# A change to a kernel

A Trainium2 kernel in Tile. Each change is traced through the code before it is run; then its result is given, and at the end why.

## The inputs

From the reference program:

~~~python
D_MODEL = 1024
BATCH = 1
SEQ = 512
DEPTH = 1
NSA_HEADS = 8
NSA_KV_GROUPS = 2
NSA_HEAD_DIM = 64
CMP_LEN = 32
CMP_STRIDE = 16
CMP_HIDDEN = 256
SEL_BLOCK = 64
SEL_TOPK = 16
WINDOW = 512
MLA_HEADS = 8
MLA_NOPE = 64
MLA_ROPE = 32
MLA_V = 64
MLA_Q_RANK = 384
MLA_KV_RANK = 256
ROPE_THETA = 10000.0
D_FF = 4 * D_MODEL
Q_BLOCK = 128
EPS = 1e-6
FORCE_BONUS = 1000.0
NSA_HG = NSA_HEADS // NSA_KV_GROUPS
NSA_Q_DIM = NSA_HEADS * NSA_HEAD_DIM
NSA_KV_DIM = NSA_KV_GROUPS * NSA_HEAD_DIM
IN_SPLITS = (NSA_Q_DIM, NSA_KV_DIM, NSA_KV_DIM, NSA_KV_DIM, NSA_KV_DIM, NSA_KV_DIM, NSA_KV_DIM,
             3 * NSA_HEADS, MLA_Q_RANK, MLA_KV_RANK, MLA_ROPE, D_MODEL, D_MODEL)
IN_DIM = sum(IN_SPLITS)
MIX_WIDTH = D_MODEL
M_HEADS = 4
M_HEAD_DIM = (MIX_WIDTH // 2) // M_HEADS
M_WIDTH = M_HEADS * M_HEAD_DIM
CONV_WIDTH = 4
CHUNK = 64
D_HEADS = 4
D_HEAD_DIM = (MIX_WIDTH // 2) // (2 * D_HEADS)
D_WIDTH = D_HEADS * 2 * D_HEAD_DIM
P_HEADS = 8
N_KEYS = 128
P_TOPK = 16
def setup_inputs(seed=0):
    out = dict(first_inputs(seed))
    for name, value in second_inputs(seed + 1).items():
        if name != "x":
            out[name + "_2"] = value
    return out
def setup_inputs(seed=0):
    import zlib
    import numpy as np
    out = dict(_drawn_inputs(seed))
    spreads = {}
    factors = {'b_ada': 3.286,
     'g_mix': 4.855,
     'pe_ck': 8.0,
     'w_ck1': 2.669,
     'pe_cv': 6.224,
     'g_cq': 8.0,
     'g_ckv': 8.0,
     'ada_b_2': 3.416,
     'norm1_g_2': 8.0,
     'conv_b_2': 25.184,
     'mlstm_norm_g_2': 8.0,
     'lambda_q1_2': 3.866,
     'lambda_k1_2': 3.61,
     'lambda_q2_2': 4.738,
     'lambda_k2_2': 4.072,
     'diff_norm_g_2': 8.0,
     'norm2_g_2': 8.0,
     'peer_w_query_2': 3.432,
     'peer_sub_keys_2': 3.425,
     'peer_u_2': 3.867,
     'peer_v_2': 3.453,
     'final_g_2': 8.416}
    for name, (base, spread) in spreads.items():
        noise = np.random.default_rng([zlib.crc32(name.encode()), seed]).standard_normal(out[name].shape)
        drawn = base * np.exp(spread * noise) if base else spread * noise
        out[name] = __import__('jax').numpy.asarray(drawn.astype(out[name].dtype))
    for name, factor in factors.items():
        out[name] = (out[name] * factor).astype(out[name].dtype)
    return out
~~~

## The kernel

This version passes the check below. Parts that the changes do not touch are left out, as marked.

~~~python
import math
from contextlib import ExitStack
import numpy as np
import concourse.bacc as bacc
import concourse.bass as bass
import concourse.tile as tile
from concourse import mybir
from concourse.bass_utils import run_bass_kernel_spmd
FT = mybir.dt.float32
FR = mybir.dt.float32r
BF = mybir.dt.bfloat16
I32 = mybir.dt.int32
U32 = mybir.dt.uint32
AF = mybir.ActivationFunctionType
OP = mybir.AluOpType
# ... lines 16 to 19 left out
D = 1024
KD = D // 128
NT = S // 128
# ... lines 23 to 34 left out
def host_constants():
# ... lines 36 to 39 left out
    kk = np.arange(512) - 384
# ... lines 41 to 48 left out
    c["qtab"] = np.concatenate([np.ones((64, S), f), cc, ss], 0).astype(f)
# ... lines 50 to 87 left out
V1 = [("b_ada", 48), ("c", 8), ("g_mix", 8), ("g_mlp", 8), ("g_final", 8), ("g_cq", 3), ("g_ckv", 2),
      ("pe_ck", 16), ("pe_cv", 16)]
V2 = [("ada_b_2", 48), ("c_2", 8), ("norm1_g_2", 8), ("norm2_g_2", 8), ("conv_w_2", 32), ("conv_b_2", 8), ("mlstm_norm_g_2", 4),
      ("diff_norm_g_2", 1)]
class K:
    def __init__(self, tc, A, offs, tap):
        self.tc, self.nc, self.A, self.offs, self.tap = tc, tc.nc, A, offs, tap
        self.es = ExitStack()
        self.n = 0
    def pool(self, name, bufs=1, side=None, space=None, es=None):
# ... lines 98 to 105 left out
    def base(self):
# ... lines 107 to 110 left out
        self.wraw = self.pool("wraw", 2, es=self.w_es)
        self.wsp = self.pool("wsp", 4, es=self.w_es)
        self.ada_es = ExitStack()
        self.adap = self.pool("ada", 1, es=self.ada_es)
        self.psum_es = None
        self.psum("ps1", mm=3, sc=2, tp=2, av=1)
# ... lines 117 to 119 left out
        self.ones = self.const.tile([128, 128], FT, name="ones")
        nc.gpsimd.memset(self.ones, 1.0)
        self.eps = self.const.tile([128, 1], FT, name="eps")
        nc.gpsimd.memset(self.eps, EPS)
# ... lines 124 to 128 left out
        self.ps = self.pool(name, 1, space=PSUM, es=self.psum_es)
        self.banks = banks
    def bank(self, tag="mm"):
        return self.ps.tile([128, 512], FT, name=tag, tag=tag, bufs=self.banks[tag])
# ... lines 133 to 136 left out
    def vecs(self, spec, name):
        nc = self.nc
        n = sum(k for _, k in spec)
        rows = self.wraw.tile([128, 8, 256], FT, name="wraw", tag="wraw").rearrange("p a b -> p (a b)")[:, :128]
        if n < 128:
            nc.gpsimd.memset(rows, 0.0)
        nc.scalar.dma_start(rows[:n, :], self.A[name])
        o, where = 0, {}
        for v, k in spec:
            where[v] = o
            o += k
        ps = self.bank("tp")
        nc.tensor.transpose(ps[:, :128], rows, self.ident)
        cols = self.const.tile([128, 128], FT, name=name + "c")
        nc.scalar.copy(cols, ps[:, :128])
        return {v: cols[:, where[v]:where[v] + k] for v, k in spec}
# ... lines 153 to 177 left out
        t = self.wraw.tile([128, 8, 256], FT, name="wraw", tag="wraw")
# ... lines 179 to 190 left out
    def projT(self, unit, rhs, tag="mm", order=None):
        ps = self.bank(tag)
# ... lines 193 to 198 left out
    def proj_fresh(self, units, rhs, order=FRESH, last=True, pss=None, fresh=False):
        fresh = fresh or pss is None
        pss = pss or [self.bank("mm") for _ in units]
        for k in order:
            for u, ps in zip(units, pss):
                self.mm3(ps[:u[0].shape[2], :], (u[0][:, k, :], u[1][:, k, :]), (rhs[0][:, k, :], rhs[1][:, k, :]),
                         fresh and k == order[0], last and k == order[-1])
        return pss
    def warm(self, func, after):
        self.nc.scalar.activation(self.junk1, after, func, scale=0.0)
    def ada(self, w, bias, ccol, mod, parts, pool=None, bufs=3):
        nc = self.nc
        pool = pool or self.adap
        for p in parts:
            acc = pool.tile([128, 512], FT, name="adacc", tag="adacc", bufs=1 if bufs < 4 else 2)
            for k in range(KD):
                t = pool.tile([128, 512], FT, name="adraw", tag="adraw", bufs=bufs)
                nc.sync.dma_start(t, w[k * 128:(k + 1) * 128, p * 512:(p + 1) * 512])
                if k == 0:
                    nc.vector.tensor_scalar(acc, t, ccol[:, 0:1], None, op0=OP.mult)
                else:
                    nc.vector.scalar_tensor_tensor(acc, t, ccol[:, k:k + 1], acc, op0=OP.mult, op1=OP.add)
                if k < KD - 1:
                    yield
            ps = self.bank("tp")
            for m in range(4):
                nc.tensor.transpose(ps[:, m * 128:(m + 1) * 128], acc[:, m * 128:(m + 1) * 128], self.ident)
            sl = slice(p * 4, p * 4 + 4)
            nc.vector.tensor_reduce(mod[:, sl], ps.rearrange("p (m n) -> p m n", m=4), AX, OP.add)
            nc.vector.tensor_tensor(mod[:, sl], mod[:, sl], bias[:, sl], OP.add)
            yield
    def run(self, gen, n=1):
        for _ in range(n):
            if next(gen, 0) == 0:
                return
    def acol(self, sc, g, name, ks=(0, KD)):
# ... lines 235 to 238 left out
    def square(self, x, pool, scale=None, tag="sq", bufs=2):
        sq = pool.tile([128, 512], FT, name="sq", tag=tag, bufs=bufs)[:, :x.shape[1]]
        kw = {} if scale is None else {"scale": scale}
        self.nc.scalar.activation(sq, x, AF.Square, **kw)
        return sq
    def sq_add(self, acc, x, pool, first, **kw):
        if first:
            s = kw.get("scale")
            self.nc.scalar.activation(acc, x, AF.Square, **({} if s is None else {"scale": s}))
            return
        sq = self.square(x, pool, **kw)
        self.nc.vector.tensor_tensor(acc, acc, sq, OP.add)
    def colsum(self, *accs, tag="sc", ts=(0, NT), n=128):
        nc = self.nc
        ps = self.bank(tag)
        for t in range(*ts):
            for i, acc in enumerate(accs):
                nc.tensor.matmul(ps[:, t * 128:t * 128 + n], acc[:, t * 128:(t + 1) * 128], self.ones[:, :n],
                                 start=i == 0, stop=i == len(accs) - 1)
        return ps.rearrange("p (t n) -> p t n", t=NT)[:, slice(*ts), 0]
    def rsq(self, s, n, pool, name):
        nc = self.nc
        r = pool.tile([128, s.shape[1]], FT, name=name)
        nc.scalar.activation(r, s, AF.Sqrt, bias=self.eps, scale=1.0 / n)
        nc.vector.reciprocal(r, r)
        return r
    def bcast(self, r, tag="sc"):
        ps = self.bank(tag)
        n = r.shape[1]
        for t in range(n):
            self.nc.tensor.matmul(ps[:, t * 128:(t + 1) * 128], r[:, t:t + 1].to_broadcast([128, 128]), self.ident,
                                  start=True, stop=True)
        return ps[:, :n * 128]
    def norm_mod(self, x, a, sh, rb, hT, pool, ts=(0, NT), ks=range(KD)):
        nc = self.nc
        sl = slice(ts[0] * 128, ts[1] * 128)
        n = sl.stop - sl.start
        for k in ks:
            t = pool.tile([128, n], FT, name="hn", tag="hn", bufs=3)
            nc.vector.scalar_tensor_tensor(t, x[:, k, sl], a[:, k:k + 1], rb, op0=OP.mult, op1=OP.mult)
            hi, lo = hT[0][:, k, sl], hT[1][:, k, sl]
            if k % 2 == 0:
                nc.scalar.activation(hi, t, AF.Identity, bias=sh[:, k:k + 1])
                nc.vector.scalar_tensor_tensor(lo, t, sh[:, k:k + 1], hi, op0=OP.add, op1=OP.subtract)
            else:
                h = pool.tile([128, n], FT, name="hf", tag="hf", bufs=2)
                nc.scalar.activation(h, t, AF.Identity, bias=sh[:, k:k + 1])
# ... lines 286 to 292 left out
    def turn(self, tail, rhs, evac, sums, root, norm, first, hT):
# ... lines 294 to 296 left out
        for i, u in tail:
            ps = self.bank("mm")
            self.part(ps, u, rhs, ks, sl[0], True, True)
            evac(i, ps, 0)
        for n, (i, u) in enumerate(tail):
            ps = self.bank("mm")
# ... lines 303 to 314 left out
        pss = [self.bank("mm" if n < 2 else "av") for n in range(len(first))]
        order = self.FRESH
        for n, k in enumerate(order):
            for u, ps in zip(units, pss):
# ... lines 319 to 325 left out
        for u, ps in zip(units[2:], pss[2:]):
            self.part(ps, u, hT, order, sl[0], True, True)
        for n, k in enumerate(order):
            for u, ps in zip(units, pss):
                self.part(ps, u, hT, [k], sl[1], n == 0, n == KD - 1)
        return pss
def softmax_head(kk, pool, q, k, rows, T, bias, scale, sums):
    nc = kk.nc
    n = (T + 1) * 128
    sc = kk.bank("sc")
    for i, (a, b) in enumerate(((0, 0), (0, 1), (1, 0))):
        nc.tensor.matmul(sc[:, :n], q[a][rows, T * 128:(T + 1) * 128], k[b][rows, :n], start=i == 0, stop=i == 2)
    P = pool.tile([128, S], FT, name="P", tag="P", bufs=PB)
    nm = pool.tile([128, 1], FT, name="nm", tag="nm", bufs=6)
    nc.vector.tensor_tensor_reduce(P[:, :n], sc[:, :n], bias[:, 384 - T * 128:512], -scale, 3e38,
                                   OP.add, OP.min, nm)
    nc.scalar.activation(P[:, :n], P[:, :n], AF.Exp, bias=nm, scale=-1.0, accum_out=sums)
    return P
def stack_q(nc, q, ps, rows, scale):
    other = slice(64 - rows.start, 128 - rows.start)
    nc.scalar.activation(q[rows, :], ps[rows, :], AF.Copy, scale=scale)
    nc.vector.scalar_tensor_tensor(q[other, :], ps[rows, :], scale, q[rows, :], op0=OP.mult, op1=OP.subtract)
def stack_k(nc, t, ps, rows):
    for o in (0, 64):
        nc.scalar.copy(t[0][o:o + 64, :], ps[rows, :])
    for o in (0, 64):
        nc.vector.tensor_tensor(t[1][o:o + 64, :], ps[rows, :], t[0][rows, :], OP.subtract)
def transposed(kk, pool, P, T, eng):
    nc = kk.nc
    n = (T + 1) * 128
    tp = kk.bank("tp")
    for b in range(T + 1):
        nc.tensor.transpose(tp[:, b * 128:(b + 1) * 128], P[:, b * 128:(b + 1) * 128], kk.ident)
    Pt = pool.tile([128, S], FT, name="Pt", tag="Pt", bufs=3)
    if eng == "act":
        nc.scalar.copy(Pt[:, :n], tp[:, :n])
    else:
        nc.vector.tensor_copy(Pt[:, :n], tp[:, :n])
    return Pt
def out_T(kk, o, oT, T, pool):
    nc = kk.nc
    tp = kk.bank("tp")
    for c in range(4):
        nc.tensor.transpose(tp[:, c * 128:(c + 1) * 128], o[:, c * 128:(c + 1) * 128], kk.ident)
    v = tp.rearrange("p (c n) -> p c n", c=4)
    kk.split_to(oT[0][:, :, T * 128:(T + 1) * 128], oT[1][:, :, T * 128:(T + 1) * 128], v)
def block1(kk, stop=None):
# ... lines 373 to 379 stand in the diff
        nc.sync.dma_start(t, A[which])
        return {n: t[:, o:o + w] for n, (o, w) in kk.offs[which].items()}
    h = kk.h = tuple(kk.hp.tile([128, KD, S], FR, name="h" + n) for n in "hl")
    win = A["w_in"]
    with ExitStack() as es:
        xp = kk.pool("xp", 1, es=es, side="right")
        xT = xp.tile([128, KD, S], FT, name="xT")
        man = tc.manual_schedule()
        man.__enter__()
# ... lines 389 to 399 stand in the diff
            if k % 2 == 0:
                raws["t"] = kk.wraw.tile([128, 8, 256], FT, name="wraw", tag="wraw")
            raws[k] = raws["t"].rearrange("p a b -> p (a b)")[:, k % 2 * 768:k % 2 * 768 + 768]
            nc.sync.dma_start(raws[k], wide[k * 128:k * 128 + 128, :])
        us = {}
        rest = [xp.tile([128, KD, 256], FR, name="rest" + n) for n in "hl"]
        def w_split(k):
            if k % 2 == 0:
                us["t"] = [kk.wsp.tile([128, 8, 128], FR, name="w" + n, tag="w" + n).rearrange("p a b -> p (a b)")
                           for n in "hl"]
            u = [t[:, k % 2 * 512:k % 2 * 512 + 512] for t in us["t"]]
            r = [t[:, k, :] for t in rest]
            nc.scalar.copy(u[0], raws[k][:, :512])
            nc.scalar.copy(r[0], raws[k][:, 512:])
            nc.gpsimd.tensor_tensor(u[1], raws[k][:, :512], u[0], OP.subtract)
# ... lines 415 to 502 stand in the diff
    np_es = ExitStack()
    npool = kk.pool("nsa", 1, es=np_es, side="right")
    cp_es = ExitStack()
    cp = kk.pool("cmp", 1, es=cp_es)
    xj = {}
    for i, nm in enumerate("kv"):
        x = xj[nm] = cp.tile([128, 16, 96], FT, name="xj" + nm)
        nc.gpsimd.memset(x, 0.0)
        for g in range(2):
            t = cp.tile([128, S], FT, name=f"kk{nm}{g}", tag="kk", bufs=2)
            nc.gpsimd.memset(t[64:128, S - 32:S], 0.0)
            nc.scalar.copy(t[0:64, :], pss[i][g * 64:g * 64 + 64, :])
            nc.vector.tensor_copy(t[64:128, 0:S - 1], pss[i][g * 64:g * 64 + 64, 1:S])
            v = t.rearrange("p (c j a) -> p j c a", j=8, a=2)
            for half in range(2):
                nc.vector.tensor_tensor(x[:, half * 8:half * 8 + 8, g * 32:g * 32 + 31], v[:, :, half:half + 31, 0],
                                        v1[f"pe_c{nm}"][:, half * 8:half * 8 + 8, None].to_broadcast([128, 8, 31]),
                                        OP.add)
    ada = kk.ada(A["w_ada"], v1["b_ada"], v1["c"], mod, range(4, 12))
    kz, vr = {}, {}
    for nm, c0 in (("s", 768), ("w", 1024)):
        kk.run(ada, 2)
        if nm == "w":
            C = consts(npool, "consts1")
        ps = pss[2 if nm == "s" else 4]
        for g in range(2):
            t = kz[nm, g] = [npool.tile([128, S], FR, name=f"k{n}{nm}{g}") for n in "hl"]
            stack_k(nc, t, ps, slice(g * 64, g * 64 + 64))
        ps = pss[3 if nm == "s" else 5]
        vt = npool.tile([128, S], FT, name="vt", tag="sneg", bufs=3)
        nc.scalar.copy(vt, ps)
        ps = kk.bank("tp")
        for t in range(NT):
            nc.tensor.transpose(ps[:, t * 128:(t + 1) * 128], vt[:, t * 128:(t + 1) * 128], kk.ident)
        v = npool.tile([128, NT, 128], FT, name="vr" + nm)
        nc.vector.tensor_copy(v, ps.rearrange("p (t n) -> p t n", t=NT))
        vr[nm] = v
    qp = {}
    for jj in range(2):
        t = kk.wraw.tile([128, 8, 256], FT, name="wraw", tag="wraw")
        v = t.rearrange("p k (g c) -> p k g c", g=2)
        for g in range(2):
            nc.sync.dma_start(v[:, :, g, :], win[:, g * 256 + jj * 128:g * 256 + jj * 128 + 128]
                              .rearrange("(k p) n -> p k n", p=128))
        for j2 in range(2):
# ... lines 548 to 551 left out
            for g in range(2):
                q = qp[g, j] = npool.tile([128, S], FR, name=f"q{g}{j}")
                rows = slice(g * 64, g * 64 + 64)
                stack_q(nc, q, ps, rows, C["qs"][rows, j:j + 1])
    C.update(consts(ao, "consts2"))
    raw = kk.wraw.tile([128, 8, 256], FT, name="wraw", tag="wraw")
# ... lines 558 to 563 left out
    ps = kk.projT(kk.wunit(raw[:, :, 0:128]), h)
# ... lines 565 to 568 left out
    pk = kk.bank("mm")
# ... lines 570 to 573 left out
    ps = kk.bank("tp")
# ... lines 575 to 580 left out
    for nm in "kv":
        w2 = cp.tile([128, 2, 64], FT, name="w2" + nm)
        nc.sync.dma_start(w2, A[f"w_c{nm}2"].rearrange("(j p) n -> p j n", p=128))
        hps = [kk.bank("mm") for _ in range(2)]
        for half in range(2):
            w1 = kk.wload(A[f"w_c{nm}1"], 0, 256, k0=half * 8)
            for j2 in range(8):
                j = half * 8 + j2
# ... lines 589 to 591 left out
        if nm == "k":
# ... lines 593 to 598 left out
            ps = kk.bank("mm")
# ... lines 600 to 604 left out
        else:
# ... lines 606 to 613 left out
            for g in range(2):
                ps = kk.bank("mm")
# ... lines 616 to 618 left out
                nc.vector.tensor_tensor(vcbd[g].rearrange("p (r n) -> p r n", r=4), ps[:, :256].rearrange("p (r n) -> p r n", r=4),
                                        C["bdv"][:, :, None].to_broadcast([128, 4, 64]), OP.mult)
# ... lines 621 to 623 left out
    def compressed(T):
        q0 = T * 128
        o = npool.tile([128, S], FT, name="o", tag="o", bufs=2)
        sc = kk.bank("mm")
# ... lines 628 to 636 left out
        nc.vector.tensor_tensor(c8, c8, C["cnd"][:, None, T * 32:(T + 1) * 32].to_broadcast([128, 8, 32]), OP.add)
        cf = cs.rearrange("p j g c -> p (j g c)")
        nc.vector.tensor_tensor(c8, c8, C["csl"][:, :, None].to_broadcast([128, 8, 32]), OP.mult)
# ... lines 640 to 642 left out
        nc.vector.tensor_tensor(c8, c8, mx[:, :, None].to_broadcast([128, 8, 32]), OP.subtract)
# ... lines 644 to 647 left out
        nc.vector.reciprocal(sm, sm)
# ... lines 649 to 651 left out
        nc.vector.tensor_tensor(cn.rearrange("p g j c -> p j g c"), cs,
                                sm.rearrange("p (j g) -> p j g", g=2)[:, :, :, None].to_broadcast([128, 4, 2, 32]),
                                OP.mult)
        cpt = npool.tile([128, 2, 128], FT, name="cpt", tag="cpt", bufs=1)
        tp = kk.bank("mm")
        for g in range(2):
            nc.tensor.transpose(tp[:, g * 128:(g + 1) * 128], cn[:, g].rearrange("p j c -> p (j c)"), kk.ident)
        nc.scalar.copy(cpt, tp[:, :256].rearrange("p (g n) -> p g n", g=2))
        av = kk.bank("mm")
        for g in range(2):
            nc.tensor.matmul(av[:, g * 256:(g + 1) * 256], cpt[:, g, :], vcbd[g], start=True, stop=True)
        nc.scalar.copy(o, av)
        return o
    gd = [kk.dram.tile([128, KD, S], FT, name=f"gd{i}") for i in range(2)]
    def branch_gates():
        for i in range(2):
            for c in range(0, D, 256):
                raw = kk.wload(win, 1976 + i * D + c, 256)
# ... lines 670 to 678 left out
    def branch(T, o, b, nm, g):
# ... lines 680 to 683 left out
        av = kk.bank("av")
        for h0 in range(0, 4, hb):
# ... lines 686 to 689 left out
            tp = kk.bank("tp")
# ... lines 691 to 694 left out
            for i, hh in enumerate(hs):
                sl = slice(i * n, (i + 1) * n)
                scale = slope[4 * g + hh]
                nm_ = npool.tile([128, 1], FT, name="nm", tag="nm", bufs=6)
                nc.vector.tensor_tensor_reduce(sneg[:, sl], sc[:, sl], C["negd"][:, 384 - q0:512], -scale, 3e38,
                                               OP.add, OP.min, nm_)
                nc.scalar.activation(P[:, sl], sneg[:, sl], AF.Exp, bias=nm_, scale=-1.0, accum_out=sums[:, hh:hh + 1])
            for i in range(hb * w):
                nc.tensor.transpose(tp[:, i * 128:(i + 1) * 128], P[:, i * 128:(i + 1) * 128], kk.ident)
            Pt = npool.tile([128, S], FT, name="Pt", tag="Pt", bufs=3)
            turn[0] += 1
            if turn[0] % 2:
                nc.scalar.copy(Pt[:, :hb * n], tp[:, :hb * n])
            else:
                nc.vector.tensor_copy(Pt[:, :hb * n], tp[:, :hb * n])
            for i, hh in enumerate(hs):
                for kb in range(w):
                    nc.tensor.matmul(av[:, hh * 128:(hh + 1) * 128], Pt[:, (i * w + kb) * 128:(i * w + kb + 1) * 128],
# ... lines 713 to 715 left out
        nc.vector.reciprocal(sg, sg)
        nc.vector.tensor_tensor(sg, sg, gate[:, T, b * 8 + g * 4:b * 8 + g * 4 + 4], OP.mult)
        tmp = npool.tile([128, 4, 64], FT, name="otmp", tag="otmp", bufs=2)
        nc.vector.tensor_tensor(tmp, av.rearrange("p (a n) -> p a n", a=4)[:, :, g * 64:g * 64 + 64],
                                sg[:, :, None].to_broadcast([128, 4, 64]), OP.mult)
# ... lines 721 to 737 left out
    with ExitStack() as es:
# ... lines 739 to 743 left out
        acc = [npool.tile([128, S], FT, name=f"lacc{i}", tag="Pt", bufs=3) for i in range(2)]
        rs = []
        for i in range(5):
# ... lines 747 to 752 left out
            kk.sq_add(acc[i // 3], zt[i], npool, i in (0, 3), tag="sneg", bufs=3)
            if i == 4:
                kk.run(gates, 1)
            if i in (3, 4):
                rs.append(kk.rsq(kk.colsum(acc[i - 3], tag="mm"), (384, 256)[i - 3], cp, f"rm{i}"))
        for a, (lo, hi, g) in enumerate(((0, 3, v1["g_cq"]), (3, 5, v1["g_ckv"]))):
            rb = kk.bcast(rs[a], "mm")
# ... lines 760 to 769 left out
        for t in range(NT):
            ps = kk.bank("mm")
# ... lines 772 to 790 left out
        ps = kk.projT(kk.wunit(e), (cT[0][:, 0:3, :], cT[1][:, 0:3, :]))
# ... lines 792 to 802 left out
    def mla_head(i, qm, km):
        sums = ap_.tile([128, NT], FT, name="sums", tag="sums", bufs=2)
        av = kk.bank("av")
        scale = 96 ** -0.5
        for Ts in ((3,), (0, 1), (2,)):
# ... lines 808 to 811 left out
            tp = kk.bank("tp")
            at, blocks = 0, []
            for T in Ts:
                n = (T + 1) * 128
                sl = slice(at, at + n)
                nc.tensor.matmul(sc[:, sl], qm[:, T * 128:(T + 1) * 128], km[:, :n], start=True, stop=True)
                nm = ap_.tile([128, 1], FT, name="nm", tag="nm", bufs=6)
                nc.vector.tensor_tensor_reduce(sneg[:, sl], sc[:, sl], cmask[:, 384 - T * 128:512], -scale, 3e38,
                                               OP.add, OP.min, nm)
                nc.scalar.activation(P[:, sl], sneg[:, sl], AF.Exp, bias=nm, scale=-1.0, accum_out=sums[:, T:T + 1])
                blocks += [(T, kb, at + kb * 128) for kb in range(T + 1)]
                at += n
            for T, kb, o_ in blocks:
                nc.tensor.transpose(tp[:, o_:o_ + 128], P[:, o_:o_ + 128], kk.ident)
            if len(Ts) == 2:
                nc.vector.tensor_copy(Pt[:, :at], tp[:, :at])
            else:
                nc.scalar.copy(Pt[:, :at], tp[:, :at])
            for T, kb, o_ in blocks:
                nc.tensor.matmul(av[:, T * 128:(T + 1) * 128], Pt[:, o_:o_ + 128],
                                 vm[:, kb, (i // 2) * 128:(i // 2) * 128 + 128], start=kb == 0, stop=kb == T)
        nc.vector.tensor_scalar(sums, sums, 1e-30, None, op0=OP.max)
        nc.vector.reciprocal(sums, sums)
        b = i % 2
        nc.vector.tensor_tensor(o[:, :, i * 64:i * 64 + 64],
                                av.rearrange("p (t n) -> p t n", t=NT)[:, :, b * 64:b * 64 + 64],
                                sums[:, :, None].to_broadcast([128, NT, 64]), OP.mult)
# ... lines 839 to 841 left out
    for i in range(8):
# ... lines 843 to 845 left out
        if i % 2:
            c = i // 2
            tp = kk.bank("tp")
            for T in range(NT):
                nc.tensor.transpose(tp[:, T * 128:(T + 1) * 128], o[:, T, c * 128:(c + 1) * 128], kk.ident)
            kk.split_to(omT[0][:, c, :], omT[1][:, c, :], tp)
# ... lines 852 to 858 left out
    with ExitStack() as es:
        y2 = kk.pool("y2", 1, es=es)
        for c in range(0, D, 256):
            raw = kk.wraw.tile([128, 8, 256], FT, name="wraw", tag="wraw")
# ... lines 863 to 881 left out
    kk.x_es = ExitStack()
    kk.xp = kk.pool("x1", 1, side="right", es=kk.x_es)
    x1 = kk.x1 = kk.xp.tile([128, KD, S], FT, name="x1")
    with ExitStack() as es:
        y2 = kk.pool("y3", 1, es=es)
        acc = y2.tile([128, S], FT, name="acc")
# ... lines 888 to 892 left out
        def evac(i, ps, half=None):
            sl = slice(0, S) if half is None else slice(half * 256, half * 256 + 256)
            nc.vector.scalar_tensor_tensor(x1[:, i, sl], ps[:, sl], mod[:, 16 + i:17 + i], xt[:, i, sl],
                                           op0=OP.mult, op1=OP.add)
            if i == WARM:
                kk.warm(AF.Sqrt, x1[:, i, 0:1])
            if i < KD - 1:
                kk.sq_add(acc[:, sl], x1[:, i, sl], y2, i == 0)
            else:
                nc.scalar.activation(sq[:, sl], x1[:, i, sl], AF.Square)
        sq = y2.tile([128, S], FT, name="sq7")
# ... lines 904 to 913 left out
        a = kk.acol(mod[:, 32:40], v1["g_mlp"], "a1")
        raws = [kk.wload(fc1, c, 256) for c in (0, 256)]
        first = [lambda i=i: kk.wunit(raws[i // 2][:, :, i % 2 * 128:i % 2 * 128 + 128], lo_eng=LO1[i]) for i in range(3)]
        kk.first = kk.turn(tail, yT, evac,
                           lambda hf: kk.colsum(acc, sq, ts=kk.HALVES[hf], n=64),
                           lambda hf, t: kk.rsq(t, D, y2, f"r{hf}"),
                           lambda hf, r: kk.norm_mod(x1, a, mod[:, 24:32], kk.bcast(r), h, y2, kk.HALVES[hf]),
# ... lines 921 to 923 left out
    v2 = kk.v2
    mod2 = kk.mod2 = kk.const.tile([128, 48], FT, name="mod2")
    win2 = A["w_in_2"]
    with ExitStack() as es:
        fp = kk.pool("mlp", 1, es=es)
        sc = fp.tile([128, KD], FT, name="siluc")
        nc.scalar.activation(sc, v2["c_2"], AF.Silu)
        ada = kk.ada(A["ada_w_2"], v2["ada_b_2"], sc, mod2, range(12))
        acc = [fp.tile([128, S], FT, name=f"acc{i}") for i in range(2)]
        sq = [fp.tile([128, S], FT, name=f"sq7{i}") for i in range(2)]
        tail = []
        def evac(i, ps, q, half=None):
            sl = slice(0, S) if half is None else slice(half * 256, half * 256 + 256)
            nc.vector.scalar_tensor_tensor(x1[:, i, sl], ps[:, sl], mod[:, 40 + i:41 + i], x1[:, i, sl],
                                           op0=OP.mult, op1=OP.add)
            if q == 3:
                for m, kw in enumerate(({}, {"scale": v1["g_final"][:, i:i + 1]})):
                    if i < KD - 1:
                        kk.sq_add(acc[m][:, sl], x1[:, i, sl], fp, i == 0, **kw)
                    else:
                        nc.scalar.activation(sq[m][:, sl], x1[:, i, sl], AF.Square, **kw)
        for q in range(4):
# ... lines 946 to 960 left out
            for c in range(0, D, 256):
# ... lines 962 to 970 left out
        raw = kk.wraw.tile([128, 8, 256], FT, name="wraw", tag="wraw")
# ... lines 972 to 983 left out
        a = kk.acol(mod2[:, 8:16], v2["norm1_g_2"], "a2")
        nc.vector.tensor_tensor(a, a, v1["g_final"], OP.mult)
        r0 = fp.tile([128, NT], FT, name="r0")
        def root(hf, s):
            r = kk.rsq(s[0], D, fp, f"r0{hf}")
# ... lines 989 to 992 left out
            r1 = kk.rsq(t, D, fp, f"r1{hf}")
            nc.vector.tensor_tensor(r1, r1, r, OP.mult)
            return r1
        kk.first = kk.turn(tail, r, lambda i, ps, hf: evac(i, ps, 3, hf),
                           lambda hf: [kk.colsum(acc[m], sq[m], ts=kk.HALVES[hf], n=64) for m in range(2)],
                           root,
                           lambda hf, r: kk.norm_mod(x1, a, mod2[:, 0:8], kk.bcast(r, "tp"), h, fp, kk.HALVES[hf]),
                           [gate_unit, unit(2056, LO2[0]), unit(2568, LO2[1])], h)
        kk.taps("x2T", x1)
        rb = kk.bcast(r0, "tp")
        for i in range(KD):
            nc.vector.scalar_tensor_tensor(x1[:, i, :], x1[:, i, :], v1["g_final"][:, i:i + 1], rb,
# ... lines 1005 to 1007 left out
def block2(kk):
    nc, A = kk.nc, kk.A
    h, x1, v2 = kk.h, kk.x1, kk.v2
    win = A["w_in_2"]
    mod = kk.mod2
# ... lines 1013 to 1021 left out
    nc.scalar.dma_start(lv, A["lambdas"][None, :].to_broadcast([128, 256]).rearrange("p (a n) -> p a n", a=4))
# ... lines 1023 to 1026 left out
    ps = kk.first.pop(0)
    g4 = lambda name: ge.tile([4, S], FT, name=name)
    ig, xf, lf, F, bl = g4("ig"), g4("xf"), g4("lf"), g4("F"), g4("bl")
    nc.scalar.activation(ig, ps[0:4, :], AF.Identity, bias=gb[:, 0:1])
    nc.scalar.activation(xf, ps[32:36, :], AF.Identity, bias=gb[:, 1:2])
    nc.scalar.activation(lf, xf, AF.Abs)
    nc.scalar.activation(lf, lf, AF.Exp, scale=-1.0)
    nc.scalar.activation(lf, lf, AF.Ln, bias=1.0)
# ... lines 1035 to 1041 left out
    for T in range(NT):
        sl = slice(T * 128, T * 128 + 128)
        last = slice(T * 128 + 127, T * 128 + 128)
        nc.vector.tensor_tensor_scan(F[:, sl], kk.ones[0:4, :], lf[:, sl], 0.0, OP.mult, OP.add)
# ... lines 1046 to 1054 left out
    nc.scalar.activation(em, em, AF.Exp, scale=-1.0)
    def gate_columns():
        ps = kk.bank("tp")
# ... lines 1058 to 1076 left out
        return kk.projT(kk.wunit(kk.wload(win, c0, 128), lo_eng="pool" if made[0] <= EARLY else "dve"), h)
    def two(name, shape, dtype=FT):
        return pb.tile(shape, dtype, name=name, tag=name, bufs=2)
    def rows(ps, dst):
        vt = pb.tile([128, S], FT, name="vt", tag="vt", bufs=3)
        nc.scalar.copy(vt, ps)
        tp = kk.bank("tp")
        for t in range(NT):
            nc.tensor.transpose(tp[:, t * 128:(t + 1) * 128], vt[:, t * 128:(t + 1) * 128], kk.ident)
        nc.vector.tensor_copy(dst, tp.rearrange("p (t n) -> p t n", t=NT))
    def diff_proj(i, q, kz, v):
# ... lines 1088 to 1092 left out
        rows(proj(3080 + i * 128), v)
        yield
    def conv(c0, i, t):
        ps = proj(c0)
# ... lines 1097 to 1100 left out
        cw = v2["conv_w_2"]
        nc.vector.tensor_scalar(y, u[:, 3:], cw[:, 24 + i:25 + i], v2["conv_b_2"][:, i:i + 1], op0=OP.mult, op1=OP.add)
# ... lines 1103 to 1105 left out
    def mlstm_proj(i, q, k, v, sg):
# ... lines 1107 to 1111 left out
        rows(proj(1024 + i * 128), v[:, :, 0:128])
# ... lines 1113 to 1115 left out
    def head_norms(i, od, hm, sg):
        ss = pb.tile([128, 2, NT], FT, name="hss", tag="hss", bufs=2)
        junk = pb.tile([128, 128], FT, name="junk", tag="junk", bufs=1)
        for a, o in enumerate((od, hm)):
            for T in range(NT):
                nc.scalar.activation(junk, o[:, T, :], AF.Square, accum_out=ss[:, a, T:T + 1])
        nc.scalar.activation(ss, ss, AF.Sqrt, bias=kk.eps, scale=1.0 / 128)
        nc.vector.reciprocal(ss, ss)
        for a, o in enumerate((od, hm)):
            nc.vector.tensor_tensor(o, o, ss[:, a, :, None].to_broadcast([128, NT, 128]), OP.mult)
            tp = kk.bank("tp")
            for T in range(NT):
                nc.tensor.transpose(tp[:, T * 128:(T + 1) * 128], o[:, T, :], kk.ident)
            if a == 0:
                nc.vector.tensor_scalar(f[4 + i], tp, v2["diff_norm_g_2"], 1.0 - (0.8 - 0.6), op0=OP.mult, op1=OP.mult)
            else:
                nc.vector.scalar_tensor_tensor(f[i], tp, v2["mlstm_norm_g_2"][:, i:i + 1], sg, op0=OP.mult, op1=OP.mult)
            yield
    def mlstm(hd, q, k, v, hm):
        cb = kk.bank("sc")
        nc.tensor.matmul(cb, kk.ident[:, hd:hd + 1].to_broadcast([128, 128]), cmz, start=True, stop=True)
        cd = ma.tile([128, NT, 128], FT, name="cd", tag="cd", bufs=1)
        nc.vector.tensor_tensor(cd, cb.rearrange("p (t n) -> p t n", t=NT),
                                C["tdiag"][:, None, :].to_broadcast([128, NT, 128]), OP.add)
# ... lines 1140 to 1142 left out
        for j in range(NT):
            n = S - j * 128
            W = ma.tile([128, S], FT, name="W", tag="W", bufs=2)
            for T in range(j, NT):
                i = pairs.index((j, T))
                src = cd[:, T, :] if T == j else cc[:, T * 128:(T + 1) * 128]
                nc.scalar.activation(W[:, T * 128:(T + 1) * 128], src, AF.Exp, bias=gc[:, i * 4 + hd:i * 4 + hd + 1],
                                     scale=-1.0)
# ... lines 1151 to 1156 left out
        for T2 in range(2):
            av = kk.bank("tp")[:, :260].rearrange("p (t n) -> p t n", t=2)
            for t in range(2):
                T = T2 * 2 + t
                for j in range(T + 1):
                    nc.tensor.matmul(av[:, t, :], Ps[j][:, T * 128:(T + 1) * 128], v[:, j, :],
                                     start=j == 0, stop=j == T)
            den = ma.tile([128, 2], FT, name="den", tag="den", bufs=2)
            nc.vector.tensor_copy(den, av[:, :, 128])
# ... lines 1166 to 1168 left out
            nc.vector.reciprocal(d2, d2)
            nc.vector.tensor_tensor(hm[:, T2 * 2:T2 * 2 + 2, :], av[:, :, 0:128],
                                    d2[:, :, None].to_broadcast([128, 2, 128]), OP.mult)
            yield
    def diff(q, kz, v, od):
        av = kk.bank("av")
        sms = pb.tile([128, NT, 2], FT, name="dsm", tag="dsm", bufs=2)
        for T in (3, 0, 2, 1):
# ... lines 1177 to 1180 left out
            nc.vector.reciprocal(sm[:, 1:2], sm[:, 1:2])
# ... lines 1182 to 1185 left out
            for kb in range(T + 1):
                nc.tensor.matmul(av[:, T * 128:(T + 1) * 128], Pt[:, kb * 128:(kb + 1) * 128], v[:, kb, :],
                                 start=kb == 0, stop=kb == T)
            yield
        nc.vector.reciprocal(sms[:, :, 0:1], sms[:, :, 0:1])
# ... lines 1191 to 1218 left out
    with ExitStack() as es:
        np_ = kk.pool("n3", 1, es=es)
        acc = np_.tile([128, S], FT, name="acc")
        sq = np_.tile([128, S], FT, name="sq7")
        def evac(i, ps, half=None):
# ... lines 1224 to 1234 left out
        kk.xrd = kk.dram.tile([128, KD, S], FT, name="xrd")
        pss = kk.proj_fresh(first, h, order)
# ... lines 1237 to 1250 left out
        kk.qraw = [kk.wload(A["peer_w_query_2"], c * 256, 256) for c in range(2)]
        first = [lambda i=i: kk.wunit(kk.qraw[i // 2][:, :, i % 2 * 128:i % 2 * 128 + 128], lo_eng=LO3[i]) for i in range(2)]
        kk.first = kk.turn(tail, h, evac,
                           lambda hf: kk.colsum(acc, sq, ts=kk.HALVES[hf], n=64),
                           lambda hf, t: kk.rsq(t, D, np_, f"r{hf}"),
                           lambda hf, r: kk.norm_mod(x1, a, mod[:, 24:32], kk.bcast(r), h, np_, kk.HALVES[hf]),
                           first, h)
# ... lines 1258 to 1266 left out
    def add(self, eng, cost, fn, deps=(), aim=0.0, nbytes=0, ring=(), after=(), lat=0.0):
        o = Op()
        o.eng, o.cost, o.fn, o.aim, o.nbytes, o.lat = eng, cost, fn, aim, nbytes, lat
        o.deps, o.after, o.n = [d for d in deps if d is not None], list(after), len(self.ops)
# ... lines 1271 to 1294 left out
        for _ in self.ops:
# ... lines 1296 to 1316 left out
ND = NT - NG
NPRE = 64
LEAD, EACH, TOTAL = 36.0, 100, 310
# ... lines 1320 to 1328 left out
def peer(kk, out):
    nc, A, h = kk.nc, kk.A, kk.h
    mod = kk.mod2
# ... lines 1332 to 1379 left out
    with ExitStack() as es:
        qp = kk.pool("query", 1, es=es)
        pss = kk.first
# ... lines 1383 to 1422 left out
    late, uraw, us, gas, vraw, vs, gts, ws = {}, {}, {}, {}, {}, {}, {}, {}
# ... lines 1424 to 1508 left out
    bufs = {"ur": 3, "u": 2, "mm": 3, "ga": 4, "sc": 2, "oh": OHB, "stg": 2}
# ... lines 1510 to 1550 left out
    def route(T, aim, span, start):
# ... lines 1552 to 1597 left out
        def rows():
# ... lines 1599 to 1718 left out
    at = LEAD - EACH
# ... lines 1720 to 1740 left out
    accs = [[kk.ps.tile([128, 512], FT, name=f"acc{t}{q}") for q in range(2)] for t in range(ND)]
# ... lines 1742 to 1764 left out
    def gains():
        for q in range(2):
            ps = kk.bank("mm")
            for k in range(4):
                nc.tensor.matmul(ps[:, k * 128:(k + 1) * 128],
                                 mod[:, 40 + q * 4 + k:41 + q * 4 + k].to_broadcast([128, 128]),
                                 kk.ident, start=True, stop=True)
            nc.scalar.copy(g2[:, halves[q]], ps)
# ... lines 1773 to 1780 left out
    def residual(t):
        src = [gacc[t][:, sl] for sl in halves] if t < NG else accs[t - NG]
        y = fp.tile([128, D], FT, name="fy", tag="fy", bufs=2)
        sq = fp.tile([128, D], FT, name="fsq", tag="fsq", bufs=1)
# ... lines 1785 to 1789 left out
        nc.scalar.activation(sq, xr[t], AF.Square, accum_out=ss)
# ... lines 1791 to 1818 left out
        ps = None
# ... lines 1820 to 1883 left out
    A = {n: nc.dram_tensor(f"in_{n}", a.shape, mybir.dt.from_np(a.dtype), kind="ExternalInput").ap()
         for n, a in arrays.items()}
    out = nc.dram_tensor("out", (S, D), FT, kind="ExternalOutput").ap()
    with tile.TileContext(nc) as tc:
        kk = K(tc, A, offs, {})
# ... lines 1889 to 1895 left out
~~~

## The check

Each version is built for the chip and then run in the instruction-level simulator with its race detector on. The run must end, and the outputs must be finite and agree with the reference within bounds. A version can fail by a data race, a semaphore race, a deadlock, NaN or inf, wrong values, a read of memory that it has not written, or a refusal by the build. The simulator fills memory that was never written with NaN and refuses most reads of bytes that still belong to an earlier tile. Tile gives a tile its slot at its first write; tiles of one tag take their slots in the order in which the code first writes them, while other ready work may be reordered; a deadlock over slots is found when the kernel is built.

## Change 1, to the kernel above

~~~diff
--- before.py
+++ after.py
@@ -373,7 +373,6 @@
     nc, A, tc = kk.nc, kk.A, kk.tc
     ph = ExitStack()
     v1 = kk.vecs(V1, "v1")
-    kk.v2 = kk.vecs(V2, "v2")
     mod = kk.const.tile([128, 48], FT, name="mod1")
     def consts(pool, which):
         t = pool.tile(list(A[which].shape), FT, name=which)
@@ -389,11 +388,14 @@
         for k in range(0, KD, 2):
             nc.sync.dma_start(xT[:, k:k + 2, :], A["x_t"][:, k:k + 2, :])
         wide = win[:, 512:1280]
-        def ada_load(k):
-            t = xp.tile([128, KD, 2, 128], FT, name="adraw", tag="adraw", bufs=4)
-            for i in range(2):
-                nc.sync.dma_start(t[:, :, i, :], A["w_ada"][:, i * D + k * 128:i * D + k * 128 + 128]
-                                  .rearrange("(r p) n -> p r n", p=128))
+        NPE = 2
+        def ada_load(p):
+            t = xp.tile([128, KD, 2, 256], FT, name="adraw", tag="adraw", bufs=3)
+            for half in range(2):
+                for i in range(2):
+                    nc.sync.dma_start(t[:, half * 4:half * 4 + 4, i, :],
+                                      A["w_ada"][half * 512:half * 512 + 512, i * D + p * 256:i * D + p * 256 + 256]
+                                      .rearrange("(r p) n -> p r n", p=128))
             return t
         raws = {}
         def w_load(k):
@@ -415,88 +417,100 @@
             nc.gpsimd.tensor_tensor(r[1], raws[k][:, 512:], r[0], OP.subtract)
             us[k] = [[t[:, i * 128:i * 128 + 128] for t in u] for i in range(4)]
             us[k] += [[t[:, i * 128:i * 128 + 128] for t in r] for i in range(2)]
-        sqs = [xp.tile([128, KD, 2, 128], FT, name="adraw", tag="adraw", bufs=4).rearrange("p a b c -> p (a b c)")
-               for _ in range(2)]
-        ads = {}
+        sqs = xp.tile([128, KD, 2, 256], FT, name="adraw", tag="adraw", bufs=3).rearrange("p a b c -> p (a b c)")
+        ads = {0: ada_load(0)}
         w_load(0)
-        ads[0] = ada_load(0)
         w_load(1)
         ads[1] = ada_load(1)
-        sq = [sqs[i // 2][:, i % 2 * 1024:i % 2 * 1024 + 1024] for i in range(4)]
+        w_load(2)
+        w_load(3)
+        sq = [sqs[:, i * 1024:i * 1024 + 1024] for i in range(4)]
+        c64 = xp.tile([128, NPE, 64], FT, name="c64")
+        nc.vector.tensor_copy(c64, v1["c"][:, :NPE, None].to_broadcast([128, NPE, 64]))
         for i in range(4):
-            v = xT[:, 2 * i:2 * i + 2, :].rearrange("p a n -> p (a n)")
-            if i < 2:
-                nc.scalar.activation(sq[i], v, AF.Square)
-            else:
-                nc.vector.tensor_tensor(sq[i], v, v, OP.mult)
-        nc.vector.tensor_tensor(sq[2], sq[2], sq[3], OP.add)
-        w_split(0)
+            nc.scalar.activation(sq[i], xT[:, 2 * i:2 * i + 2, :].rearrange("p a n -> p (a n)"), AF.Square)
+            if i:
+                nc.vector.tensor_tensor(sq[0], sq[0], sq[i], OP.add)
+        kk.v2 = kk.vecs(V2, "v2")
         kk.warm(AF.Sqrt, kk.eps)
-        pss = [kk.bank(t) for t in ("mm", "mm", "mm", "av", "sc", "sc")]
-        r = xp.tile([128, NT], FT, name="r1")
-        for i in range(3):
-            for t in range(NT):
-                for a in range(2):
-                    o = a * 512 + t * 128
-                    nc.tensor.matmul(pss[t][:, :64], sq[i][:, o:o + 128], kk.ones[:, :64],
-                                     start=i == 0 and a == 0, stop=i == 2 and a == 1)
-        for t in range(NT):
-            nc.scalar.activation(r[:, t:t + 1], pss[t][:, :1], AF.Sqrt, bias=kk.eps, scale=1.0 / D)
-        accs, ps = {}, None
-        def ada_sum(k):
-            acc = accs[k] = xp.tile([128, 2, 128], FT, name="adacc", tag="adacc", bufs=2)
-            for r_ in range(KD):
+        s = kk.colsum(sq[0][:, :512], sq[0][:, 512:], tag="tp", n=64)
+        accs = {}
+        def ada_sum(p, rows):
+            for r_ in rows:
                 c = v1["c"][:, r_:r_ + 1]
-                if r_ == 0:
-                    nc.vector.tensor_scalar(acc, ads[k][:, r_], c, None, op0=OP.mult)
+                if p not in accs:
+                    accs[p] = xp.tile([128, 2, 256], FT, name="adacc", tag="adacc", bufs=2)
+                    nc.vector.tensor_scalar(accs[p], ads[p][:, r_], c, None, op0=OP.mult)
                 else:
-                    nc.vector.scalar_tensor_tensor(acc, ads[k][:, r_], c, acc, op0=OP.mult, op1=OP.add)
-        def ada_col(k):
-            for i in range(2):
-                o = k % 4 * 128 + i * 64
-                nc.tensor.matmul(ps[:, o:o + 64], accs[k][:, i, :], kk.ones[:, :64], start=True, stop=True)
+                    nc.vector.scalar_tensor_tensor(accs[p], ads[p][:, r_], c, accs[p], op0=OP.mult, op1=OP.add)
+        def area(p, i):
+            return ps[:, p % 2 * 256 + i * 64:p % 2 * 256 + i * 64 + 64]
+        def ada_col(p):
+            for i in range(4):
+                nc.tensor.matmul(area(p, i), accs[p][:, i // 2, i % 2 * 128:i % 2 * 128 + 128], kk.ones[:, :64],
+                                 start=True, stop=True)
         a = kk.const.tile([128, KD], FT, name="a0")
         two = [t[:, :16].rearrange("p (a b) -> p a b", a=2) for t in (mod, v1["b_ada"])]
-        def gains(k):
-            o = k % 4 * 128
-            nc.vector.tensor_tensor(two[0][:, :, k], ps[:, o:o + 128].rearrange("p (a b) -> p a b", a=2)[:, :, 0],
-                                    two[1][:, :, k], OP.add)
-            nc.vector.scalar_tensor_tensor(a[:, k:k + 1], mod[:, 8 + k:9 + k], 1.0, v1["g_mix"][:, k:k + 1],
-                                           op0=OP.add, op1=OP.mult)
+        def add_up(to, p, at, b):
+            v = ps[:, at * 256:at * 256 + 256].rearrange("p (a j n) -> p a j n", a=2, j=2)[:, :, :, 0]
+            nc.vector.tensor_tensor(to[:, :, 2 * p:2 * p + 2], v, b[:, :, 2 * p:2 * p + 2], OP.add)
+        def gains(p):
+            add_up(two[0], p, p % 2, two[1] if p else two[0])
+            nc.vector.scalar_tensor_tensor(a[:, 2 * p:2 * p + 2], mod[:, 8 + 2 * p:10 + 2 * p], 1.0,
+                                           v1["g_mix"][:, 2 * p:2 * p + 2], op0=OP.add, op1=OP.mult)
         ts = {}
         def scaled(k):
-            ts[k] = xp.tile([128, 512], FT, name="hn", tag="hn", bufs=3)
+            ts[k] = kk.adap.tile([128, 512], FT, name="adraw", tag="adraw", bufs=3)
             nc.vector.scalar_tensor_tensor(ts[k], xT[:, k, :], a[:, k:k + 1], rb, op0=OP.mult, op1=OP.mult)
             nc.scalar.activation(h[0][:, k, :], ts[k], AF.Identity, bias=mod[:, k:k + 1])
         def low(k):
             nc.vector.scalar_tensor_tensor(h[1][:, k, :], ts[k], mod[:, k:k + 1], h[0][:, k, :],
                                            op0=OP.add, op1=OP.subtract)
-        def project(k):
-            terms = [(0, 0), (1, 0), (0, 1)]
+        pss = [kk.bank(t) for t in ("mm", "mm", "mm", "av", "sc", "sc")]
+        def project(k, terms):
             units = list(range(6))
             for c, i in [(c, i) for c in terms for i in units] if k < KD - 1 else [(c, i) for i in units for c in terms]:
-                nc.tensor.matmul(pss[i], us[k][i][c[0]], h[c[1]][:, k, :], start=k == 0 and c == terms[0],
-                                 stop=k == KD - 1 and c == terms[-1])
-        ada_sum(0)
-        nc.vector.reciprocal(r, r)
+                nc.tensor.matmul(pss[i], us[k][i][c[0]], h[c[1]][:, k, :], start=k == 0 and c == (0, 0),
+                                 stop=k == KD - 1 and c == (0, 1))
+        ada_sum(0, range(NPE, 5))
+        r = kk.rsq(s, D, xp, "r1")
+        w_split(0)
+        ps = kk.bank("tp")
+        for i in range(4):
+            for r_ in range(NPE):
+                nc.tensor.matmul(area(1, i), ads[0][:, r_, i // 2, i % 2 * 128:i % 2 * 128 + 128], c64[:, r_, :],
+                                 start=r_ == 0, stop=r_ == NPE - 1)
         rb = kk.bcast(r, "tp")
-        ps = kk.bank("tp")
+        ada_sum(0, range(5, KD))
+        w_split(1)
+        add_up(two[0], 0, 1, two[1])
         ada_col(0)
         gains(0)
-        scaled(0)
-        for k in range(KD):
-            if k + 2 < KD:
-                w_load(k + 2)
-                ads[k + 2] = ada_load(k + 2)
-            if k + 1 < KD:
-                w_split(k + 1)
-                ada_sum(k + 1)
-                ada_col(k + 1)
+        for p in range(4):
+            k = 2 * p
+            if p < 2:
+                ads[p + 2] = ada_load(p + 2)
+                w_load(k + 4)
+                w_load(k + 5)
+            scaled(k)
+            scaled(k + 1)
+            if p < 3:
+                w_split(k + 2)
+                w_split(k + 3)
+                ada_sum(p + 1, range(1))
             low(k)
-            if k + 1 < KD:
-                gains(k + 1)
-                scaled(k + 1)
-            project(k)
+            if p < 3:
+                ada_sum(p + 1, range(1, 2))
+            low(k + 1)
+            project(k, [(0, 0), (1, 0), (0, 1)])
+            if p < 3:
+                ada_sum(p + 1, range(2, KD))
+                project(k + 1, [(0, 0), (1, 0)])
+                ada_col(p + 1)
+                project(k + 1, [(0, 1)])
+                gains(p + 1)
+            else:
+                project(k + 1, [(0, 0), (1, 0), (0, 1)])
         man.__exit__(None, None, None)
     ao = kk.pool("ao", 1, es=ph)
     onT = tuple(ao.tile([128, 4, S], FR, name="on" + n) for n in "hl")
~~~

### Trace

1. The diff, in order.
   - `kk.vecs(V2, "v2")` leaves the top of `block1`. It touches tag `wraw` of pool `wraw`, tag `tp`, and const `v2c`.
   - `ada_load` now fills [128, 8, 2, 256] by four DMAs. Tag `adraw` of `xp` goes from 4 slots to 3.
   - `sqs` becomes one tile. `w_load(0..3)` and two `ada_load` calls come up front, and `c64` [128, 2, 64] is new.
   - Squares run on ACT with DVE adds, then `kk.vecs(V2, "v2")` is called, then `colsum` on tag `tp`.
   - `ada_sum`, `ada_col`, `add_up` and `gains` work on pairs of k. `area` indexes the bank `ps`.
   - `scaled` writes `adraw` of `kk.adap` instead of `hn`.
   - `project` takes its terms. The loop makes 4 trips of two k each.

2. `ada_load(p)`: half 0 fills r 0..3 from rows 0..511, and half 1 fills r 4..7 from rows 512..1023. Columns are i*1024 + p*256 .. +256, and p=3 ends at 1024 for i=0 and 2048 for i=1. The whole tile is written, and no index passes its end.

3. Are the sums over rows complete? For p=0, `ada_sum(0, range(NPE, 5))` starts at row 2 because 0 is not in `accs`, and `range(5, KD)` ends it. Rows 0 and 1 go through TensorE with `c64[:, r_, :]`, which is `v1["c"]` column r_ repeated 64 times. For p=1..3, rows 0, then 1, then 2..7 are added. Each row is counted once.

4. Does `ps` mix accumulation groups? `area(1, i)` covers columns 256 + 64i. Each i opens and closes its two-matmul group before the next starts. The PSUM page of the Trainium skill says a first matmul clears bits over the bank but leaves data, so the finished areas survive. `add_up(two[0], 0, 1, two[1])` reads 256..511 at n=0, all four areas written. `ada_col(0)` fills 0..255, and `gains(0)` adds it to `mod`, which by then holds bias plus the TensorE part. For p=1 the areas at 256 are rewritten and `two[1]` is the bias. For p=3 the slice is 6:8. The values close correctly.

5. Bank count for `tp` (2 banks): V1, V2, s, `ps`, `rb`. `s` is read by `rsq` before `ps` is first written, and the V2 bank is read by its ACT copy earlier. `rb` reuses the bank of `s`. At most `ps` and `rb` stay live to the end of the loop. Tags mm, sc and av are taken 3, 2 and 1 times by `pss`, matching `mm=3, sc=2, av=1`. No shortage there.

6. `adraw` of `xp` (3 slots): first writes come as ads[0], ads[1], sqs. At p=0, `ada_load(2)` needs a slot; ads[0] was last read by `ada_sum(0, range(5, KD))` and sqs by `colsum`, both earlier. At p=1, `ada_load(3)` takes the other. Closed in code order. `adraw` of `adap` holds `ts[k]` and `ts[k+1]`; both are read by `low` before the next trip's second tile needs a third slot back.

7. Space: `xp` changes by +16 KiB (`adraw` 32 to 48), +2 KiB (`adacc`), +0.5 KiB (`c64`) and -6 KiB (`hn`). The other printed tiles are `xT` 16, `rest` 16, `h` 32, `wraw` 16, `wsp` 32 and `adap` 8 KiB. With 52.5 KiB of `adraw`, `adacc` and `c64`, that is about 173 KiB plus small constants, so the printed lines show no overflow.

8. Now `wraw`. The pool is `self.pool("wraw", 2, es=self.w_es)`, and both `vecs` and `w_load` use `tag="wraw"` with no own `bufs`. That gives two slots, called A and B.
   - V1: `rows` in A, read by a transpose, then free.
   - `w_load(0)`: k % 2 == 0, so tile t0 in B. `w_load(1)` fills t0's second part.
   - `w_load(2)`: tile t1 in A, once V1's transpose is done. `w_load(3)` fills t1.
   - `kk.vecs(V2, "v2")`: a third live tile. It needs A or B back.

9. Who reads t0 and t1? t0 is read by `w_split(0)` and `w_split(1)`, and t1 by `w_split(2)` and `w_split(3)`. In the new text `w_split(0)` stands after `r = kk.rsq(s, D, xp, "r1")`, and `w_split(1)` after `ada_sum(0, range(5, KD))`. Both come later than `vecs`. Release needs every accessor, so neither slot is free when V2's rows are first written.

10. What is V2's first write? The spec sums to 48+8+8+8+32+8+4+1 = 117, below 128, so `nc.gpsimd.memset(rows, 0.0)` comes first, on GpSimd. It must wait for t0, whose last readers include `nc.gpsimd.tensor_tensor(r[1], raws[k][:, 512:], r[0], OP.subtract)` on the same engine, later in the code. Likewise `nc.scalar.dma_start(rows[:n, :], ...)` sits on the ACT queue ahead of `nc.scalar.copy(u[0], raws[k][:, :512])`. The PSUM page of the Trainium skill calls the ScalarE and GpSimdE queues strict FIFO, so if issued in code order the memset waits for work behind it.

11. Can reordering save it? A free scheduler could move `w_split(0)` and `w_split(1)` ahead, since neither depends on `v2`. This block, however, is inside `man = tc.manual_schedule()`, entered before the loads and left only after the loop. The internals of that call are not printed; its name and the hand-laid interleaving of loads, splits and sums indicate code order. Under that order nothing ever frees a slot.

12. Was the old text consistent with code order? V1 and V2 took A and B before the block and were finished. `w_load(0)` took one slot and `w_load(2)` the other. `w_load(4)` at k=2 needed t0, whose `w_split(1)` stood at k=0. Every reuse followed its release in the text, so the old order never exposed this cycle.

13. Weighing: arithmetic, PSUM areas, space and the other tags close. The `wraw` rotation does not. Three tiles on two slots, with the readers that free the first placed behind the third tile's write in a manually ordered block, give a cycle that slot allocation should find at build. The one doubt is whether the manual block permits reordering. The forecast is a deadlock over `wraw` slots.

Verdict before the run: it deadlocks (chance of passing: 17 in 100).

### Result

The version deadlocked.

~~~text
DeadlockException: Deadlock detected!
Tile wraw_130 (needed by I-131, InstMemset from kernel.py::142) is waiting for a slot of tag 'wraw' (without tag= or offset=, a tile's tag is its name) of pool 'wraw' (bufs=2); all of that tag's slots are held by wraw_110, wraw_118.
Tile adraw_195 (needed by I-196, InstDMACopy from kernel.py::396) is waiting for a slot of tag 'adraw' (without tag= or offset=, a tile's tag is its name) of pool 'xp' (bufs=3); all of that tag's slots are held by adraw_104, adraw_105, adraw_113.
If the tiles on a line above must be live at the same time, raise bufs= for their tag or give some of them another tag.
  line 1901, in kernel: with tile.TileContext(nc) as tc:
~~~

## Trying a fix

Steps 8 to 10 found it. `wraw_130`, whose I-131 is the memset at line 142, is V2's `rows`; `wraw_110` and `wraw_118` are t0 and t1. The `adraw_195` line is likely `ada_load(2)`, stalled behind it. V2 must precede t1.

~~~diff
--- before.py
+++ after.py
@@ -423,6 +423,4 @@
         w_load(1)
         ads[1] = ada_load(1)
-        w_load(2)
-        w_load(3)
         sq = [sqs[:, i * 1024:i * 1024 + 1024] for i in range(4)]
         c64 = xp.tile([128, NPE, 64], FT, name="c64")
@@ -433,4 +431,6 @@
                 nc.vector.tensor_tensor(sq[0], sq[0], sq[i], OP.add)
         kk.v2 = kk.vecs(V2, "v2")
+        w_load(2)
+        w_load(3)
         kk.warm(AF.Sqrt, kk.eps)
         s = kk.colsum(sq[0][:, :512], sq[0][:, 512:], tag="tp", n=64)
~~~

V1 and t0 take the two `wraw` slots, V2 reuses V1's and t1 reuses V2's after its transpose. `w_load(4)` then follows `w_split(1)`, and `w_load(6)` follows `w_split(3)`, so every reuse has its release in front. `ads[0]` and `sqs` are released before `ada_load(2)`. No space or bank is added. The risk left is a numeric fault that the simulator had not yet reached. Chance of passing: 86 in 100.

The patched version passed the check.

The run confirms the order V1, t0, V2, t1 on two `wraw` slots, in the simulator and not on a chip. The patch cures the fault. Its two moved lines ran only together. In it `w_load(2)` waits for V2's transpose. "V2 must precede t1" is too strict: behind `man.__exit__(None, None, None)`, after all eight `w_split` calls, the call would also find a slot by this count.

## Why change 1 failed

The rule is that a slot comes back only after every accessor of its tile, and the deadlock shows that in this hand-ordered block no later reader is moved ahead of the call that waits. Before the change `kk.vecs(V2, "v2")` stood ahead of `man.__enter__()`, and its readers needed nothing from the `w_split` calls.

On a chip. The build stops while the instructions are being ordered, so no program exists and nothing reaches a chip.

The trace in hindsight. Steps 8 and 9 decided the case and hold: two live `wraw` tiles, a third wanted, and `w_split(0)` and `w_split(1)` placed later than `vecs`. Step 10 named the very instruction, the memset, from the sum 117.

Step 11 rested on the unprinted internals of `manual_schedule`; the result settles its doubt, since nothing was moved ahead to free a slot. Step 6 closed the `xp` tag `adraw` in code order. The message lists that tag as jammed too, but the patched version passes with its 3 slots unchanged, so the closure holds once the `wraw` order is mended.

To carry over. When a helper call that takes a tile of a shared tag is moved into a manually scheduled block, count the tiles of that tag already written and find where their last readers stand. If `bufs` tiles are live and each has a reader that the schedule keeps behind the call's first write, the build deadlocks.
